# A change to a kernel

A Trainium2 kernel in raw Bass. Each change is traced through the code before it is run; then its result is given, and at the end why.

## The inputs

From the reference program:

~~~python
D_MODEL = 1024
BATCH = 1
SEQ = 256
DEPTH = 2
N_BRANCH = 4
MIX_W = 256
SGU_GROUPS = 4
SGU_CHUNK = 128
N_Q_HEADS = 4
N_KV_HEADS = 2
HEAD_DIM = 64
WINDOW = 128
ROT_DIM = HEAD_DIM // 4
ROPE_THETA = 500000.0
SHORT_CONV = 3
CONFORMER_CONV = 31
N_GROUPS = 4
EXPERTS_PER_GROUP = 4
N_EXPERTS = N_GROUPS * EXPERTS_PER_GROUP
TOP_K = 2
D_EXPERT = 256
EPS = 1e-6
IN_WIDTHS = (MIX_W, MIX_W,
             N_Q_HEADS * HEAD_DIM, N_KV_HEADS * HEAD_DIM, N_KV_HEADS * HEAD_DIM,
             MIX_W, MIX_W, MIX_W,
             MIX_W, MIX_W)
D_IN = sum(IN_WIDTHS)
kernel_name = 'hybrid_gated_branches_hier_moe'
_drawn_inputs = setup_inputs
def setup_inputs(seed: int = 0) -> dict:
    key = jax.random.key(seed)
    ks = jax.random.split(key, 32)
    L = DEPTH
    f32 = jnp.float32
    def nrm(k, shape, scale):
        return jax.random.normal(k, shape, dtype=f32) * scale
    def gain(k, shape):
        return 1.0 + nrm(k, shape, 0.02)
    return {
        'x': nrm(ks[0], (BATCH, SEQ, D_MODEL), 1.0),
        'positions': jnp.broadcast_to(jnp.arange(SEQ, dtype=jnp.int32)[None], (BATCH, SEQ)),
        'norm1_g': gain(ks[1], (L, D_MODEL)),
        'w_in': nrm(ks[2], (L, D_MODEL, D_IN), D_MODEL ** -0.5),
        'sgu_ln_g': gain(ks[3], (L, MIX_W)),
        'sgu_ln_b': nrm(ks[4], (L, MIX_W), 0.02),
        'sgu_w': nrm(ks[5], (L, SGU_GROUPS, SGU_CHUNK, SGU_CHUNK), SGU_CHUNK ** -0.5),
        'sgu_b': gain(ks[6], (L, SGU_GROUPS, SGU_CHUNK)),
        'q_norm_g': gain(ks[7], (L, HEAD_DIM)),
        'k_norm_g': gain(ks[8], (L, HEAD_DIM)),
        'sinks': nrm(ks[9], (L, N_Q_HEADS), 0.5),
        'conv3_w': nrm(ks[10], (L, SHORT_CONV, MIX_W), SHORT_CONV ** -0.5),
        'conv31_w': nrm(ks[11], (L, CONFORMER_CONV, MIX_W), CONFORMER_CONV ** -0.5),
        'conv31_b': nrm(ks[12], (L, MIX_W), 0.02),
        'cnorm_g': gain(ks[13], (L, MIX_W)),
        'cnorm_b': nrm(ks[14], (L, MIX_W), 0.02),
        'w_branch': nrm(ks[15], (L, N_BRANCH, MIX_W, D_MODEL), MIX_W ** -0.5),
        'w_gate': nrm(ks[16], (L, D_MODEL, N_BRANCH * D_MODEL), D_MODEL ** -0.5),
        'b_gate': nrm(ks[17], (L, N_BRANCH * D_MODEL), 0.02),
        'w_o': nrm(ks[18], (L, D_MODEL, D_MODEL), D_MODEL ** -0.5),
        'norm2_g': gain(ks[19], (L, D_MODEL)),
        'w_group': nrm(ks[20], (L, D_MODEL, N_GROUPS), D_MODEL ** -0.5),
        'b_group': nrm(ks[21], (L, N_GROUPS), 0.01),
        'w_expert': nrm(ks[22], (L, D_MODEL, N_EXPERTS), D_MODEL ** -0.5),
        'b_expert': nrm(ks[23], (L, N_EXPERTS), 0.01),
        'w_e_gate': nrm(ks[24], (L, N_EXPERTS, D_MODEL, D_EXPERT), D_MODEL ** -0.5),
        'w_e_up': nrm(ks[25], (L, N_EXPERTS, D_MODEL, D_EXPERT), D_MODEL ** -0.5),
        'w_e_down': nrm(ks[26], (L, N_EXPERTS, D_EXPERT, D_MODEL), D_EXPERT ** -0.5),
    }
def setup_inputs(seed=0):
    import zlib
    import numpy as np
    out = dict(_drawn_inputs(seed))
    spreads = {}
    factors = {'sgu_ln_g': 20.708,
     'sgu_ln_b': 13.836,
     'q_norm_g': 4.017,
     'k_norm_g': 6.623,
     'sinks': 69.518,
     'cnorm_g': 12.097,
     'cnorm_b': 12.986,
     'b_gate': 3.25,
     'b_group': 90.123,
     'b_expert': 20.924,
     'sgu_b': 5.951,
     'norm2_g': 3.518}
    for name, (base, spread) in spreads.items():
        noise = np.random.default_rng([zlib.crc32(name.encode()), seed]).standard_normal(out[name].shape)
        drawn = base * np.exp(spread * noise) if base else spread * noise
        out[name] = __import__('jax').numpy.asarray(drawn.astype(out[name].dtype))
    for name, factor in factors.items():
        out[name] = (out[name] * factor).astype(out[name].dtype)
    return out
~~~

## The kernel

This version passes the check below. Parts that the changes do not touch are left out, as marked.

~~~python
from contextlib import ExitStack
import numpy as np
import concourse.bass as bass
from concourse import mybir
F32 = mybir.dt.float32
F32R = mybir.dt.float32r
I32 = mybir.dt.int32
ALU = mybir.AluOpType
ACT = mybir.ActivationFunctionType
AX = mybir.AxisListType.X
P = 128
EPS = 1e-6
# ... lines 13 to 18 left out
def trunk(nc, x_in, positions, norm1_g, w_in, sgu_ln_g, sgu_ln_b, sgu_w, sgu_b, q_norm_g, k_norm_g, sinks,
          conv3_w, conv31_w, conv31_b, cnorm_g, cnorm_b, w_branch, w_gate, b_gate, w_o,
          norm2_g, w_group, b_group, w_expert, b_expert, w_e_gate, w_e_up, w_e_down, out):
    DEPTH, D, D_IN = w_in.shape
    SEQ = x_in.shape[1]
    T = SEQ // P
    KT = D // P
    NBR, MIX = w_branch.shape[1], w_branch.shape[2]
    CT = MIX // P
# ... lines 28 to 35 left out
    NG = w_group.shape[2]
# ... lines 37 to 71 left out
    with ExitStack() as ctx:
# ... lines 73 to 80 left out
        a_hi = sb("a_hi", [P, 2048], F32R)
        a_lo = sb("a_lo", [P, 2048], F32R)
# ... lines 83 to 85 left out
        y_lo = sb("y_lo", [P, NBR, CT * SEQ], F32R)
# ... lines 87 to 97 left out
        g2 = sb("g2", [P, KT])
# ... lines 99 to 113 left out
        ident = sb("ident", [P, P])
        ones = sb("ones", [P, P])
# ... lines 116 to 124 left out
        warm = sb("warm", [1, 1])
# ... lines 126 to 144 left out
        r1 = take(24 * T).rearrange("p (i t) -> p i t", t=T)
# ... lines 146 to 148 left out
        cwf = take(NG * 18).rearrange("p (g m) -> p g m", g=NG)
# ... lines 150 to 153 left out
        cnt = take(4 * NG).rearrange("p (i g) -> p i g", g=NG)
        pr = take(T * NE).rearrange("p (t g e) -> p t g e", t=T, g=NG)
        cmr = sb("cmr", [P, T, 18], F32R)
        tab_f = sb("tab_f", [P, 3, 8])
        tab = sb("tab", [P, 3, 8], I32)
        h_hi = a_hi[:, :].rearrange("p (k s) -> p k s", k=KT)
        h_lo = a_lo[:, :].rearrange("p (k s) -> p k s", k=KT)
        xt_hi = a_hi[:, :].rearrange("p (k t s) -> p t k s", t=T, k=KT)
        xt_lo = a_lo[:, :].rearrange("p (k t s) -> p t k s", t=T, k=KT)
        g_hi = y_lo[:, 2:4, :].rearrange("p a s -> p (a s)").rearrange("p (k s) -> p k s", k=KT)
        g_lo = y_hi[:, 2:4, :].rearrange("p a s -> p (a s)").rearrange("p (k s) -> p k s", k=KT)
        z_hi, z_lo = a_hi[:, 0:1024], a_lo[:, 0:1024]
        flat_g = gates[:, :, :, :, :].rearrange("p h n f s -> p (h n f s)")
        xg = flat_g[:, 0:4096].rearrange("p (k s) -> p k s", k=KT)
        sq_dump = flat_g[:, 4096:6144].rearrange("p (t d) -> p t d", t=T)
        sil = flat_g[:, 6144:6144 + 512].rearrange("p (b f) -> p b f", b=2)
        hid = flat_g[:, 6656:6656 + 512].rearrange("p (b f) -> p b f", b=2)
        diag = flat_g[:, 7168:7168 + SEQ].rearrange("p (t s) -> p t s", t=T)
        qkv = flat_g[:, 6144:7168].rearrange("p (t n) -> p t n", t=T)
        qk_t = flat_g[:, 7168:7936].rearrange("p (t n) -> p t n", t=T)
        sel = y_hi[:, 0:2, :].rearrange("p a s -> p (a s)").rearrange("p (t s) -> p t s", t=T)
        sel_t = a_hi[:, 1024:1024 + SEQ]
        hd_hi = y_lo[:, 0, :].rearrange("p (b f s) -> p b f s", b=2, f=FT)
        hd_lo = y_lo[:, 1, :].rearrange("p (b f s) -> p b f s", b=2, f=FT)
# ... lines 178 to 189 left out
        posb = y_tmp[:, SEQ:2 * SEQ]
        yc_out = c_gate[:, :, :].rearrange("p c s -> p (c s)")
        dn = [y_tmp[:, 0:SEQ], y_tmp[:, SEQ:2 * SEQ], c_b[:, 0, :]]
        Y_BANKS = ((4, 5), (6, 7), (4, 5), (6, 7), (1, 2), (3, 0), (4, 5), (6, 7))
# ... lines 194 to 201 stand in the diff
        hi_done = sem("hi_done")
        split_done = sem("split_done")
# ... lines 204 to 211 left out
        def S(name):
            if name not in names:
                names[name] = sem(name)
            return names[name]
# ... lines 216 to 222 left out
            def do(self, ins):
                ins.then_inc(self.s, 1)
                self.n += 1
                self.eng.wait_ge(self.s, self.base + self.n)
# ... lines 227 to 234 left out
        def _(sp):
            for t in range(T):
                sp.dma_start(x[:, t, :], x_in[0, P * t:P * t + P, :]).then_inc(x_loaded[t], 16)
            sp.dma_start(posi[:, :], positions[0].rearrange("(t p) -> p t", p=P),
                         allow_slow_non_contiguous=True).then_inc(pos_loaded, 16)
            def norm_gains(l):
                sp.dma_start(g1[:, :], norm1_g[l].rearrange("(p c) -> p c", c=KT)).then_inc(par_g, 16)
            def mixer_parameters(l):
                sp.dma_start(lng[:, :], row(sgu_ln_g, l)).then_inc(par_a, 16)
                sp.dma_start(lnb[:, :], row(sgu_ln_b, l)).then_inc(par_a, 16)
                sp.dma_start(sgw[:, :, :], sgu_w[l].rearrange("g t s -> t g s")).then_inc(par_a, 16)
                sp.dma_start(sgb[:, :], sgu_b[l]).then_inc(par_a, 16)
                sp.dma_start(qg[:, :], row(q_norm_g, l)).then_inc(par_a, 16)
                sp.dma_start(kg[:, :], row(k_norm_g, l)).then_inc(par_a, 16)
                sp.dma_start(snk[:, :], row(sinks, l)).then_inc(par_a, 16)
                r = 0
                for w, k in ((conv31_w, K31), (conv31_b, 1), (cnorm_g, 1), (cnorm_b, 1), (conv3_w, K3)):
                    src = w[l] if k > 1 else w[l].unsqueeze(0)
                    sp.dma_start(rows[r:r + k, :], src).then_inc(par_a, 16)
                    r += k
                sp.dma_start(brow[0:BR, :], b_gate[l].rearrange("(r p) -> r p", p=P)).then_inc(par_a, 16)
                sp.dma_start(brow[BR:BR + KT, :], norm2_g[l].rearrange("(c p) -> c p", p=P)).then_inc(par_a, 16)
            def row(w, l):
                return w[l].unsqueeze(0).to_broadcast([P, w.shape[1]])
            def router_parameters(l):
                sp.dma_start(wr[:, :, 0:NG], w_group[l].rearrange("(c p) e -> p c e", p=P)).then_inc(par_r, 16)
                sp.dma_start(wr[:, :, NG:NR], w_expert[l].rearrange("(c p) e -> p c e", p=P)).then_inc(par_r, 16)
                sp.dma_start(rb[:, 0:NG], row(b_group, l)).then_inc(par_r, 16)
                sp.dma_start(rb[:, NG:NR], row(b_expert, l)).then_inc(par_r, 16)
                sp.dma_start(g2[:, :], norm2_g[l].rearrange("(p c) -> p c", c=KT)).then_inc(par_r, 16)
            def load(at, n, kind, i, h, l, e=None, table=False):
                slot = at.slot(n, RAW)
                sp.wait_ge(split_done, at.ring(n))
                if table:
                    sp.wait_ge(S("tab_ready"), l + 1)
                dst = raw[:, slot, :]
                for j in range(DMAS):
# ... lines 272 to 299 left out
                    sp.dma_start(d, s).then_inc(landed[slot], 16)
# ... lines 301 to 307 left out
            sp.wait_ge(S("tab_zero"), 1)
            for l in range(DEPTH):
                before = sp.value_load(tab[0:1, 0, 7:8], min_val=0, max_val=DEPTH * (NG + 1)) if l else 0
# ... lines 311 to 313 left out
                with sp.Fori(0, NG - 1) as g:
                    at = At(l, before + g, True)
                    for n, (kind, i, h) in enumerate(units_m):
                        load(at, n, kind, i, h, l, g * EPG + i, table=n == NM - 1)
                npass = sp.value_load(tab[0:1, 0, 6:7], min_val=NG, max_val=NG + 1)
                with sp.Fori(NG - 1, npass) as p:
                    g = sp.value_load(tab[0:1, 0, bass.ds(p, 1)], min_val=0, max_val=NG - 1)
                    at = At(l, before + p, True)
# ... lines 322 to 324 left out
                first_units(At(l + 1, before + npass, False), nxt)
                if l < DEPTH - 1:
# ... lines 327 to 333 stand in the diff
                sp.dma_start(out[0, P * t:P * t + P, :], x[:, t, :]).then_inc(stored, 16)
            sp.wait_ge(par_a, 16 * 14 * DEPTH)
            sp.wait_ge(par_g, 16 * DEPTH)
            sp.wait_ge(par_r, 16 * 5 * DEPTH)
            sp.wait_ge(stored, 16 * T)
        @block.gpsimd
        def _(pool):
# ... lines 341 to 346 left out
            step(g.memset(ones[:, :], 1.0))
            step(g.memset(ident[:, :], 0.0))
# ... lines 349 to 398 left out
        def _(act):
            a = nc.scalar
            def hi(at, n):
                slot = at.slot(n, RAW)
                act.wait_ge(landed[slot], at.landed(n))
                act.wait_ge(unit_used, at.ring(n))
                w = width(n, at.moe)
                a.activation(w_hi[:, at.slot(n, PART), 0:w], raw[:, slot, 0:w], ACT.Copy).then_inc(hi_done, 1)
            def used(at, n):
                act.wait_ge(unit_used, at.unit(n) + PART + 1)
            def pass_tokens(half, slot):
                a.activation(g_hi[:, 4 * half:4 * half + 4, :], xg[:, 4 * half:4 * half + 4, bass.ds(slot, P)],
                             ACT.Copy).then_inc(S("gp_hi"), 1)
# ... lines 412 to 421 left out
            for l in range(DEPTH):
                act.wait_ge(par_g, 16 * (l + 1))
                for k in range(KT):
# ... lines 425 to 427 left out
                    a.activation(h_hi[:, k, :], bank[4 + k % 4][:, 256 * (k // 4):256 * (k // 4) + 256], ACT.Identity,
                                 scale=g1[:, k:k + 1]).then_inc(S("h_hi_done"), 1)
                before = act.value_load(tab[0:1, 0, 7:8], min_val=0, max_val=DEPTH * (NG + 1)) if l else 0
# ... lines 431 to 488 left out
                a.activation(st[:, 4, :, :].rearrange("p t h -> p (t h)"), st[:, 3, :, :].rearrange("p t h -> p (t h)"),
                             ACT.Exp).then_inc(S("exp_done"), 1)
# ... lines 491 to 516 left out
                a.activation(dn[1], dn[1], ACT.Exp, scale=-0.5).then_inc(S("dr0_done"), 1)
                act.wait_ge(S("dx_done"), l + 1)
                for c in range(CT):
                    a.activation(d_sig[:, c, :], d_acc[:, c, :], ACT.Silu, bias=cols[:, c, K31 + 2:K31 + 3],
                                 scale=cols[:, c, K31 + 1:K31 + 2]).then_inc(S("yd_done"), 1)
# ... lines 522 to 549 left out
                at = At(l, before, True)
                hi(at, 0)
                def square_mid(t, h):
# ... lines 553 to 560 stand in the diff
                    a.activation(xr[:, t, 0:4, :].rearrange("p c s -> p (c s)"), bank[X_BANKS[t][0]][:, :],
# ... lines 562 to 591 stand in the diff
                        act.wait_ge(unit_used, at.unit((1, 3, 6, 9)[e]) + PART + 1)
                        if not first and e == 0:
                            act.wait_ge(S("rcur_done"), PP)
                        a.activation(sil[:, e % 2, :], bank[6 + e % 2][:, 0:F], ACT.Silu,
                                     scale=rslot[:, 0:1] if first else rcur).then_inc(S("sil_done"), 1)
                    def hidden(e):
# ... lines 598 to 605 stand in the diff
                    hi(at, 5)
                    hidden(0)
                    hi(at, 6)
# ... lines 609 to 618 left out
                    pass_tokens(0, next_slot)
                    pass_tokens(1, next_slot)
                    act.wait_ge(S("sil_done"), EPG * PP + EPG)
                    hi(ahead, 0)
                    a.activation(rcur, rslot[:, tile_next], ACT.Copy).then_inc(S("rcur_done"), 1)
                    hidden(3)
                    hi(ahead, 1)
                    for h in range(2):
                        if h == 0:
                            act.wait_ge(S("y_bank"), PP + 1)
# ... lines 629 to 634 left out
                with act.Fori(1, npass) as p:
                    tile_next = act.value_load(tab[0:1, 1, bass.ds(p + 1, 1)], min_val=0, max_val=NG - 1)
# ... lines 637 to 643 left out
        def _(dve):
            v = nc.vector
            step = Steps(dve, dve_step)
            def lo(at, n):
                slot, part = at.slot(n, RAW), at.slot(n, PART)
                dve.wait_ge(hi_done, at.unit(n) + 1)
                w = width(n, at.moe)
                v.tensor_tensor(w_lo[:, part, 0:w], raw[:, slot, 0:w], w_hi[:, part, 0:w].bitcast(F32),
                                ALU.subtract).then_inc(split_done, 1)
            def pass_low(passes, half, slot):
                dve.wait_ge(S("gp_hi"), 2 * passes + half + 1)
                k = slice(4 * half, 4 * half + 4)
                v.tensor_tensor(g_lo[:, k, :], xg[:, k, bass.ds(slot, P)], g_hi[:, k, :].bitcast(F32),
                                ALU.subtract).then_inc(S("gp_lo"), 1)
# ... lines 658 to 704 left out
            for l in range(DEPTH):
                for k in range(KT):
                    dve.wait_ge(S("h_hi_done"), KT * l + k + 1)
                    v.scalar_tensor_tensor(out=h_lo[:, k, :], in0=bank[4 + k % 4][:, 256 * (k // 4):256 * (k // 4) + 256],
                                           scalar=g1[:, k:k + 1], in1=h_hi[:, k, :].bitcast(F32),
                                           op0=ALU.mult, op1=ALU.subtract).then_inc(S("h_lo_done"), 1)
                before = dve.value_load(tab[0:1, 0, 7:8], min_val=0, max_val=DEPTH * (NG + 1)) if l else 0
# ... lines 712 to 856 left out
                for i, (src, n) in enumerate(((u_t[:, :], 0), (yc_out, 2))):
                    dve.wait_ge(S("y_hi_done"), 4 * l + i + 1)
                    v.tensor_tensor(y_lo[:, n, :], src, y_hi[:, n, :].bitcast(F32), ALU.subtract).then_inc(S("y_lo_done"), 1)
# ... lines 860 to 864 left out
                v.tensor_tensor(y_lo[:, 1, :], bank[6][:, :], y_hi[:, 1, :].bitcast(F32), ALU.subtract).then_inc(S("y_lo_done"), 1)
                lo(at, 24)
                dve.wait_ge(S("dvar_done"), l + 1)
                v.tensor_scalar(dn[0], bank[5][:, 0:SEQ], 1.0 / MIX, EPS, ALU.mult, ALU.add).then_inc(S("dv_done"), 1)
# ... lines 869 to 873 left out
                v.tensor_tensor(d_acc[:, :, :], d_acc[:, :, :], bc(dn[1], [P, CT, SEQ], 1), ALU.mult).then_inc(S("dx_done"), 1)
                dve.wait_ge(S("y_hi_done"), 4 * (l + 1))
                v.tensor_tensor(y_lo[:, 3, :], d_sig[:, :, :].rearrange("p c s -> p (c s)"),
                                y_hi[:, 3, :].bitcast(F32), ALU.subtract).then_inc(S("y_lo_done"), 1)
                lo(at, 25)
                def merged_low(k):
                    dve.wait_ge(S("m_hi_done"), KT * l + k + 1)
                    v.tensor_tensor(h_lo[:, k, :], prod[:, k % 2, 2, :], h_hi[:, k, :].bitcast(F32),
                                    ALU.subtract).then_inc(S("m_lo_done"), 1)
# ... lines 883 to 923 left out
                at_m = At(l, before, True)
                goh, gm = r4[:, 3], r1[:, 0]
                rk, ov, pos = r1[:, 11], r1[:, 14], r1[:, 17]
                small_ps = bank[small_bank]
# ... lines 928 to 933 left out
                                    ALU.add).then_inc(S("n2_ms"), 1)
                def turned(t):
# ... lines 936 to 945 stand in the diff
                    step.do(v.scalar_tensor_tensor(out=lg[:, t, :], in0=small_ps[:, LG[t]:LG[t] + NR],
                                                   scalar=rs2[:, t:t + 1], in1=rb[:, :], op0=ALU.mult, op1=ALU.add))
# ... lines 948 to 950 left out
                    step.do(v.tensor_reduce(r1[:, 1, t:t + 1], r4[:, 0, t, :], AX, ALU.max))
                    v.tensor_scalar(goh[:, t, :], r4[:, 0, t, :], r1[:, 1, t:t + 1], None,
                                    ALU.is_equal).then_inc(S("goh_done"), 1)
                def place(t):
                    dve.wait_ge(S("rank_done"), T * l + t + 1)
                    step.do(v.tensor_tensor(r4[:, 8, t, :], small_ps[:, RANK[t]:RANK[t] + NG], goh[:, t, :], ALU.mult))
                    step.do(v.tensor_reduce(pos[:, t:t + 1] if t == 0 else rk[:, t:t + 1], r4[:, 8, t, :], AX, ALU.add))
                def select(t):
                    v.tensor_scalar(sel[:, t, :], iota[:, :], pos[:, t:t + 1], None, ALU.is_equal).then_inc(S("sel_done"), 1)
                dve.wait_ge(S("o_half"), l + 1)
                add_mid(0, 0)
                add_mid(0, 1)
# ... lines 963 to 981 stand in the diff
                wi = lambda i: bc(widx[:, i, :], [P, T, NG], 1)
# ... lines 983 to 996 stand in the diff
                    step.do(v.tensor_reduce(m, val, AX, ALU.max))
                    step.do(v.tensor_tensor(dst, val, b4(m), ALU.is_equal))
# ... lines 999 to 1017 stand in the diff
                step.do(v.tensor_tensor(r1[:, 20, :], r1[:, 19, :], r1[:, 8, :], ALU.mult))
                step.do(v.tensor_tensor(r1[:, 19, :], r1[:, 19, :], r1[:, 10, :], ALU.mult))
                step.do(v.tensor_tensor(r1[:, 20, :], r1[:, 20, :], r1[:, 10, :], ALU.mult))
                step.do(v.tensor_tensor(r4[:, 9], oh1, b4(r1[:, 19, :]), ALU.mult))
                step.do(v.tensor_tensor(r4[:, 10], oh2, b4(r1[:, 20, :]), ALU.mult))
                step.do(v.tensor_tensor(r4[:, 9], r4[:, 9], r4[:, 10], ALU.add))
                step.do(v.tensor_tensor(cmf[:, :, 4:8], r4[:, 9], b4(ov), ALU.mult))
                v.tensor_tensor(cmf[:, :, 0:4], r4[:, 9], cmf[:, :, 4:8], ALU.subtract).then_inc(S("cmf_done"), 1)
                v.tensor_copy(cmr[:, :, 16], rs2[:, :]).then_inc(S("cm_hi_done"), 1)
                dve.wait_ge(S("cmf_done"), l + 1)
                v.tensor_copy(cmr[:, :, 0:8], cmf[:, :, :]).then_inc(S("cm_hi_done"), 1)
# ... lines 1029 to 1038 stand in the diff
                step.do(v.tensor_tensor(rslot, cwf[:, :, 16], cwf[:, :, 17], ALU.add))
                step.do(v.tensor_scalar(rslot, rslot, float(D ** 0.5), None, ALU.mult))
                v.tensor_tensor(cwt[:, :, :].rearrange("p (m g) e -> p m g e", m=2),
# ... lines 1042 to 1048 stand in the diff
                    step.do(v.tensor_reduce(tab_f[:, 0, NG:NG + 1], cnt[:, 2, :], AX, ALU.add))
                    step.do(v.tensor_reduce(tab_f[:, 1, NG:NG + 1], cnt[:, 3, :], AX, ALU.add))
                    step.do(v.tensor_scalar(tab_f[:, 2, NG:NG + 1], tab_f[:, 1, NG:NG + 1], float(NG), None, ALU.add))
                    step.do(v.tensor_reduce(tab_f[:, 0, 6:7], cnt[:, 1, :], AX, ALU.add))
# ... lines 1053 to 1056 left out
                dve.wait_ge(S("posb_read"), l + 1)
                cwf2 = cwt.rearrange("p q e -> p (q e)")
                def expert_pass(at, PP, tile, tile_next, cw, first):
                    def hidden(e):
                        dve.wait_ge(S("sil_done"), EPG * PP + e + 1)
                        w = cwf2[:, e:e + 1] if first else cwf2[:, bass.ds(cw * EPG + e, 1)]
# ... lines 1063 to 1065 left out
                    def hidden_lo(e):
                        dve.wait_ge(S("hd_hi_done"), EPG * PP + e + 1)
                        v.tensor_tensor(hd_lo[:, e % 2, :, :].rearrange("p f s -> p (f s)"), bank[6 + e % 2][:, 0:F],
                                        hd_hi[:, e % 2, :, :].rearrange("p f s -> p (f s)").bitcast(F32),
                                        ALU.subtract).then_inc(S("hd_lo_done"), 1)
                    lo(at, 3)
                    hidden(0)
                    if first:
# ... lines 1074 to 1083 left out
                    lo(at, 9)
                    lo(at, 10)
# ... lines 1086 to 1093 stand in the diff
                    lo(ahead, 1)
                    if not first:
                        dve.wait_ge(S("scattered"), PP)
                    v.tensor_scalar(sel_t, posb[:, :], icol[:, tile], None, ALU.is_equal)
                    for h in range(2):
                        dve.wait_ge(S("z_hi_done"), 2 * PP + h + 1)
                        last = v.tensor_tensor(z_lo[:, 512 * h:512 * h + 512], bank[4 + h][:, :],
                                               z_hi[:, 512 * h:512 * h + 512].bitcast(F32), ALU.subtract)
                    last.then_inc(S("selt_done"), 1)
                expert_pass(at, before, slice(0, 1), P, 0, True)
# ... lines 1104 to 1106 left out
                with dve.Fori(1, npass) as p:
                    tile = dve.value_load(tab[0:1, 1, bass.ds(p, 1)], min_val=0, max_val=NG - 1)
                    tile_next = dve.value_load(tab[0:1, 1, bass.ds(p + 1, 1)], min_val=0, max_val=NG - 1)
# ... lines 1110 to 1113 left out
                for i in range(4):
                    if i == 0:
                        dve.wait_ge(S("scat_half"), l + 1)
                    elif i == 2:
                        dve.wait_ge(S("scattered"), before + npass)
# ... lines 1119 to 1123 left out
        def _(pe):
            mm = nc.tensor.matmul
# ... lines 1126 to 1144 left out
            for l in range(DEPTH):
# ... lines 1146 to 1153 left out
                before = pe.value_load(tab[0:1, 0, 7:8], min_val=0, max_val=DEPTH * (NG + 1)) if l else 0
# ... lines 1155 to 1349 left out
                def logits(t, part):
                    pe.wait_ge(S("xr_dve" if part else "xr_act"), T * l + t + 1)
                    for c in range(4 * part, 4 * part + 4):
                        last = mm(bank[small_bank][:, LG[t]:LG[t] + NR], xr[:, t, c, :], wrs[:, c, :], start=c == 0,
# ... lines 1354 to 1356 left out
                def rank(t):
                    ps = bank[small_bank][:, RANK[t]:RANK[t] + NG]
                    pe.wait_ge(S("goh_done"), T * l + t + 1)
                    if t:
                        for i in range(T):
                            mm(bank[small_bank][:, COUNT:COUNT + NG], ones[:, :], r4[:, 3, i, :], start=i == 0,
                               stop=i == T - 1)
                    mm(ps, ones[0:1, :], icol[0:1, :], start=True, stop=False)
                    if t:
                        mm(ps, ones[:, :], r4[:, 3, 0, :], start=False, stop=False)
                    mm(ps, below[:, :], r4[:, 3, t, :], start=False, stop=True).then_inc(S("rank_done"), 1)
                def gather(t, k):
                    for i in range(2):
                        last = mm(bank[GT_BANKS[k]][:, :], (xt_hi, xt_lo)[i][:, t, k, :], sel[:, t, :],
                                  start=t == 0 and i == 0, stop=t == T - 1 and i == 1)
                    return last
                pe.wait_ge(S("y_evac"), 16 * l + 10)
                for k in range(6):
                    project_half(0, k)
# ... lines 1376 to 1398 left out
                        last.then_inc(unit_used, 1)
                rank(0)
# ... lines 1401 to 1407 stand in the diff
                for k in range(3, 5):
                    gather(0, k)
                rank(1)
# ... lines 1411 to 1430 stand in the diff
                    pe.wait_ge(S("g_act"), KT * (l + 1))
                    pe.wait_ge(S("cw_read"), l + 1)
                    pe.wait_ge(S("posb_read"), l + 1)
                    for i in range(4):
                        mm(bank[i][:, :], zero[:, 0:P], zero[:, P:P + 512], start=True, stop=False, skip_group_check=True)
                def scatter(final=False):
                    for i in range(4):
# ... lines 1438 to 1440 left out
                        for zz in (z_hi, z_lo):
                            last = mm(bank[i][:, :], sel_t[:, P * t:P * t + P], zz[:, 512 * h:512 * h + 512],
                                      start=False, stop=zz is z_lo, skip_group_check=True)
                    last.then_inc(S("scattered"), 1)
                G = [g_hi, g_lo]
# ... lines 1446 to 1453 stand in the diff
                            k = 4 * h + c
                            last = three(bank[6 + e % 2][:, :].rearrange("p (w f) -> p w f", w=2), both(G, k),
                                         [w[:, :, c, :] for w in wp], k == 0, k == KT - 1)
                        last.then_inc(unit_used, 1)
                    def hidden_tp(e):
                        pe.wait_ge(S("hid_done"), EPG * PP + e + 1)
                        for f in range(FT):
                            last = tp(bank[6 + e % 2][:, P * f:P * f + P], hid[:, e % 2, P * f:P * f + P], ident[:, :])
                        last.then_inc(S("hid_tp"), 1)
# ... lines 1463 to 1468 stand in the diff
                                last.then_inc(S("y_bank"), 1)
                            for f in range(FT):
                                last = three(bank[4 + h][:, :], both(HD_, e % 2, f), both(wp, f, slice(512 * h, 512 * h + 512)),
# ... lines 1472 to 1480 stand in the diff
                    if not first:
                        pe.wait_ge(S("selt_done"), PP)
                    down(0, 4)
                    gate_up(2, 0, 5)
                    hidden_tp(1)
                    gate_up(2, 1, 6)
                    down(1, 7)
                    gate_up(3, 0, 8)
                    hidden_tp(2)
                    gate_up(3, 1, 9)
                    down(2, 10)
                    hidden_tp(3)
                    if first:
# ... lines 1494 to 1502 left out
                pe.wait_ge(S("selt_done"), before + npass)
# ... lines 1504 to 1520 left out
~~~

## The check

Each version is built for the chip and then run in the instruction-level simulator with its race detector on. The run must end, and the outputs must be finite and agree with the reference within bounds. A version can fail by a data race, a semaphore race, a deadlock, NaN or inf, wrong values, a read of memory that it has not written, or a refusal by the build. The simulator fills memory that was never written with NaN and refuses most reads of bytes that still belong to an earlier tile. The race detector takes semaphore waits and drains, with what follows from them, as order. Queue order serves between TensorE's matmuls and transposes, except in the row-tile case below; on another engine it does not order a compute instruction's write after an earlier compute instruction's read, whatever the distance. It also counts as data races, when nothing orders them, two engines on one PSUM bank and 32-partition quadrant, reads included; two matmuls from different row tiles of one tiling mode into one bank and quadrant; and two Pool instructions in which different Q7 cores both read or both write the same 16 partitions, the cores being counted from each operand's start partition. A wait on an engine's compute instruction covers its earlier compute instructions. Most reads of SBUF or PSUM bytes last written under another tensor's name are refused, padding included.

## Change 1, to the kernel above

~~~diff
--- before.py
+++ after.py
@@ -194,8 +194,8 @@
         Y_AFTER = {2: 0, 3: 1, 6: 2, 7: 3}
         O_BANKS = ((1, 2), (3, 0))
         X_BANKS = ((6, 7), (4, 5))
-        GT_BANKS = (2, 6, 7, 3, 0, 4, 5, 2)
-        small_bank = 1
+        GT_BANKS = (6, 7, 2, 3, 0, 4, 5, 1)
+        small_bank, cw_bank = 1, 2
         LG, RANK, COUNT, POSB = (0, 32), (64, 68), 72, 256
         bank = [ctx.enter_context(nc.psum_tensor(f"bank{i}", [P, 512], F32)) for i in range(8)]
         landed = [sem(f"landed{i}") for i in range(RAW)]
@@ -327,7 +327,7 @@
                     sp.wait_ge(S("x_mid"), 4 * (l + 1))
                     norm_gains(nxt)
                     mixer_parameters(nxt)
-                    sp.wait_ge(S("gp_hi"), 2 * (before + l) + 2)
+                    sp.wait_ge(S("g_act"), KT * (l + 1))
                     router_parameters(nxt)
             for t in range(T):
                 sp.wait_ge(S("x_out"), 2 * T * (DEPTH - 1) + 2 * t + 2)
@@ -553,8 +553,8 @@
                     act.wait_ge(S("x_mid"), 4 * l + 2 * t + h + 1)
                     a.activation(sq_dump[:, t, 512 * h:512 * h + 512], x[:, t, 512 * h:512 * h + 512], ACT.Square,
                                  accum_out=ss2[:, t, h:h + 1]).then_inc(S("n2_ssq"), 1)
-                def rows_hi(t):
-                    a.activation(xt_hi[:, t, :, :], x[:, t, :].rearrange("q (p c) -> q c p", c=KT),
+                def rows_hi(t, s0, s1):
+                    a.activation(xt_hi[:, t, :, s0:s1], x[:, t, KT * s0:KT * s1].rearrange("q (p c) -> q c p", c=KT),
                                  ACT.Copy).then_inc(S("xt_hi_done"), 1)
                 def turned(t):
                     act.wait_ge(S("xr_t"), 4 * l + 2 * t + 1)
@@ -562,30 +562,43 @@
                                  ACT.Copy).then_inc(S("xr_act"), 1)
                 square_mid(0, 0)
                 square_mid(0, 1)
-                rows_hi(0)
+                rows_hi(0, 0, P)
                 turned(0)
                 hi(at, 1)
                 square_mid(1, 0)
+                rows_hi(1, 0, P // 2)
                 turned(1)
                 a.activation(warm[:, 0:1], ones[0:1, 0:1], ACT.Exp)
                 square_mid(1, 1)
-                rows_hi(1)
+                rows_hi(1, P // 2, P)
                 hi(at, 2)
+                hi(at, 3)
                 act.wait_ge(S("gd_done"), l + 1)
                 a.activation(r4[:, 2, :, :].rearrange("p t g -> p (t g)"), r4[:, 1, :, :].rearrange("p t g -> p (t g)"),
                              ACT.Exp).then_inc(S("ge_done"), 1)
                 act.wait_ge(par_r, 16 * 5 * (l + 1))
-                for k in range(KT):
+                def first_tokens(k):
                     act.wait_ge(S("g_tp"), KT * l + k + 1)
+                    a.activation(g_hi[:, k, :], bank[GT_BANKS[k]][:, 0:P], ACT.Identity,
+                                 scale=g2[:, k:k + 1]).then_inc(S("g0_hi"), 1)
+                def keep_tokens(k):
+                    act.wait_ge(S("g0_lo"), KT * l + k + 1)
                     a.activation(xg[:, k, :], bank[GT_BANKS[k]][:, :], ACT.Identity,
                                  scale=g2[:, k:k + 1]).then_inc(S("g_act"), 1)
-                    if k == 4:
-                        act.wait_ge(S("g_act"), KT * l + 4)
-                        pass_tokens(0, 0)
-                        act.wait_ge(S("dm_done"), l + 1)
-                        a.activation(r1[:, 8, :], r1[:, 7, :], ACT.Exp).then_inc(S("x2_done"), 1)
-                act.wait_ge(S("g_act"), KT * (l + 1))
-                pass_tokens(1, 0)
+                for k in range(4):
+                    first_tokens(k)
+                keep_tokens(0)
+                first_tokens(4)
+                keep_tokens(1)
+                for k in range(5, KT):
+                    first_tokens(k)
+                act.wait_ge(S("dm_done"), l + 1)
+                a.activation(r1[:, 8, :], r1[:, 7, :], ACT.Exp).then_inc(S("x2_done"), 1)
+                keep_tokens(2)
+                keep_tokens(3)
+                a.activation(warm[:, 0:1], ones[0:1, 0:1], ACT.Silu)
+                for k in range(4, KT):
+                    keep_tokens(k)
                 def expert_pass(at, PP, tile_next, next_slot, first):
                     ahead = At(l, PP + 1, True)
                     def silu(e):
@@ -598,8 +611,8 @@
                         act.wait_ge(S("hid_tp"), EPG * PP + e + 1)
                         a.activation(hd_hi[:, e % 2, :, :].rearrange("p f s -> p (f s)"), bank[6 + e % 2][:, 0:F],
                                      ACT.Copy).then_inc(S("hd_hi_done"), 1)
-                    a.activation(warm[:, 0:1], ones[0:1, 0:1], ACT.Silu)
-                    hi(at, 3)
+                    if not first:
+                        hi(at, 3)
                     hi(at, 4)
                     act.wait_ge(S("cw_read"), l + 1)
                     silu(0)
@@ -936,10 +949,10 @@
                     dve.wait_ge(S("xr_t"), 4 * l + 2 * t + 2)
                     v.tensor_copy(xr[:, t, 4:8, :].rearrange("p c s -> p (c s)"),
                                   bank[X_BANKS[t][1]][:, :]).then_inc(S("xr_dve"), 1)
-                def rows_lo(t):
-                    dve.wait_ge(S("xt_hi_done"), T * l + t + 1)
-                    v.tensor_tensor(xt_lo[:, t, :, :], x[:, t, :].rearrange("q (p c) -> q c p", c=KT),
-                                    xt_hi[:, t, :, :].bitcast(F32), ALU.subtract).then_inc(S("xt_lo_done"), 1)
+                def rows_lo(n, t, s0, s1):
+                    dve.wait_ge(S("xt_hi_done"), 3 * l + n + 1)
+                    v.tensor_tensor(xt_lo[:, t, :, s0:s1], x[:, t, KT * s0:KT * s1].rearrange("q (p c) -> q c p", c=KT),
+                                    xt_hi[:, t, :, s0:s1].bitcast(F32), ALU.subtract).then_inc(S("xt_lo_done"), 1)
                 def choose_group(t):
                     dve.wait_ge(S("lg_done"), T * l + t + 1)
                     dve.wait_ge(S("n2_rs"), T * l + t + 1)
@@ -963,19 +976,19 @@
                 lo(at_m, 0)
                 mean_square(0)
                 turned(0)
-                lo(at_m, 1)
+                rows_lo(0, 0, 0, P)
                 dve.wait_ge(S("o_part"), l + 1)
                 add_mid(1, 0)
-                rows_lo(0)
                 choose_group(0)
                 step.do(v.memset(ov[:, 0:1], 0.0))
+                lo(at_m, 1)
                 used(NA - 1)
                 add_mid(1, 1)
                 place(0)
                 select(0)
                 mean_square(1)
                 turned(1)
-                rows_lo(1)
+                rows_lo(1, 1, 0, P // 2)
                 choose_group(1)
                 dve.wait_ge(S("goh_done"), T * (l + 1))
                 b4 = lambda ap: bc(ap, [P, T, NG], 2)
@@ -983,14 +996,14 @@
                 v.tensor_tensor(r4[:, 1], lg[:, :, 0:NG], b4(gm), ALU.subtract).then_inc(S("gd_done"), 1)
                 step.do(v.tensor_tensor(lq[:, :, :], widx[:, 3:5, :], bc(goh[:, 1, :], [P, 2, NG], 1), ALU.mult))
                 step.do(v.tensor_reduce(r1[:, 12, :], lq[:, :, :], AX, ALU.add))
+                rows_lo(2, 1, P // 2, P)
                 place(1)
                 step.do(v.tensor_scalar(ov[:, 1:2], rk[:, 1:2], r1[:, 12, 0:1], None, ALU.is_ge))
                 step.do(v.tensor_scalar(r1[:, 16, 1:2], rk[:, 1:2], -2.0, r1[:, 12, 1:2], ALU.mult, ALU.add))
                 step.do(v.scalar_tensor_tensor(out=pos[:, 1:2], in0=r1[:, 16, 1:2], scalar=ov[:, 1:2], in1=rk[:, 1:2],
                                                op0=ALU.mult, op1=ALU.add))
+                step.do(v.tensor_copy(cnt[:, 0, :], small_ps[:, COUNT:COUNT + NG]))
                 select(1)
-                for t in range(T):
-                    v.tensor_scalar(diag[:, t, :], ident[:, :], pos[:, t:t + 1], None, ALU.mult).then_inc(S("diag_done"), 1)
                 at = at_m
                 el = lg[:, :, NG:NR].rearrange("p t (g e) -> p t g e", g=NG)
                 def first_max(dst, val, m, i):
@@ -999,19 +1012,30 @@
                     step.do(v.tensor_tensor(dst, dst, wi(0), ALU.mult))
                     step.do(v.tensor_reduce(r1[:, i, :], dst, AX, ALU.max))
                     step.do(v.tensor_tensor(dst, dst, b4(r1[:, i, :]), ALU.is_equal))
+                def first_low(k):
+                    dve.wait_ge(S("g0_hi"), KT * l + k + 1)
+                    v.scalar_tensor_tensor(out=g_lo[:, k, :], in0=bank[GT_BANKS[k]][:, 0:P], scalar=g2[:, k:k + 1],
+                                           in1=g_hi[:, k, :].bitcast(F32), op0=ALU.mult,
+                                           op1=ALU.subtract).then_inc(S("g0_lo"), 1)
                 step.do(v.tensor_tensor(pr, el, bc(goh, [P, T, NG, EPG], 3), ALU.mult))
                 ein, oh1, e2, oh2 = r4[:, 4], r4[:, 5], r4[:, 6], r4[:, 7]
                 step.do(v.tensor_reduce(ein, pr.rearrange("p t g e -> p t e g"), AX, ALU.add))
                 first_max(oh1, ein, r1[:, 3], 4)
+                first_low(0)
+                first_low(1)
                 step.do(v.scalar_tensor_tensor(out=e2, in0=oh1, scalar=NEG, in1=ein, op0=ALU.mult, op1=ALU.add))
                 first_max(oh2, e2, r1[:, 5], 6)
                 v.tensor_tensor(r1[:, 7, :], r1[:, 5, :], r1[:, 3, :], ALU.subtract).then_inc(S("dm_done"), 1)
+                first_low(2)
+                first_low(3)
                 dve.wait_ge(S("ge_done"), l + 1)
                 step.do(v.tensor_reduce(r1[:, 9, :], r4[:, 2], AX, ALU.add))
                 step.do(v.reciprocal(r1[:, 10, :], r1[:, 9, :]))
-                step.do(v.tensor_copy(cnt[:, 0, :], small_ps[:, COUNT:COUNT + NG]))
+                for k in range(4, KT):
+                    first_low(k)
                 step.do(v.tensor_scalar(cnt[:, 1, :], cnt[:, 0, :], float(P), None, ALU.is_gt))
-                pass_low(before + l, 0, 0)
+                for t in range(T):
+                    v.tensor_scalar(diag[:, t, :], ident[:, :], pos[:, t:t + 1], None, ALU.mult).then_inc(S("diag_done"), 1)
                 dve.wait_ge(S("x2_done"), l + 1)
                 step.do(v.tensor_scalar(r1[:, 18, :], r1[:, 8, :], 1.0, None, ALU.add))
                 step.do(v.reciprocal(r1[:, 19, :], r1[:, 18, :]))
@@ -1029,10 +1053,9 @@
                 dve.wait_ge(S("cm_hi_done"), 2 * (l + 1))
                 v.tensor_tensor(cmr[:, :, 17], rs2[:, :], cmr[:, :, 16].bitcast(F32), ALU.subtract).then_inc(S("cm_lo_done"), 1)
                 v.tensor_tensor(cmr[:, :, 8:16], cmf[:, :, :], cmr[:, :, 0:8].bitcast(F32), ALU.subtract).then_inc(S("cm_lo_done"), 1)
-                pass_low(before + l, 1, 0)
                 lo(at, 2)
                 dve.wait_ge(S("cw_done"), l + 1)
-                step.do(v.tensor_copy(cwf[:, :, :], small_ps[:, 0:NG * 18].rearrange("p (g n) -> p g n", g=NG)))
+                step.do(v.tensor_copy(cwf[:, :, :], bank[cw_bank][:, 0:NG * 18].rearrange("p (g n) -> p g n", g=NG)))
                 step.do(v.tensor_tensor(cwt[:, :, :].rearrange("p (m g) e -> p g m e", m=2),
                                         cwf[:, :, 0:8].rearrange("p g (m e) -> p g m e", m=2),
                                         cwf[:, :, 8:16].rearrange("p g (m e) -> p g m e", m=2), ALU.add))
@@ -1042,7 +1065,7 @@
                                 cwt[:, :, :].rearrange("p (m g) e -> p m g e", m=2),
                                 rslot.unsqueeze(1).unsqueeze(3).to_broadcast([P, 2, NG, EPG]),
                                 ALU.mult).then_inc(S("cw_read"), 1)
-                v.tensor_copy(posb[:, :], small_ps[:, POSB:POSB + SEQ]).then_inc(S("posb_read"), 1)
+                v.tensor_copy(posb[:, :], bank[cw_bank][:, POSB:POSB + SEQ]).then_inc(S("posb_read"), 1)
                 def pass_table():
                     step.do(v.tensor_tensor(cnt[:, 2, :], cnt[:, 1, :], widx[:, 1, :], ALU.mult))
                     step.do(v.tensor_tensor(cnt[:, 3, :], cnt[:, 1, :], widx[:, 2, :], ALU.mult))
@@ -1086,8 +1109,8 @@
                     hidden_lo(2)
                     lo(at, 11)
                     hidden(3)
-                    pass_low(PP + l + 1, 0, tile_next)
-                    pass_low(PP + l + 1, 1, tile_next)
+                    pass_low(PP, 0, tile_next)
+                    pass_low(PP, 1, tile_next)
                     hidden_lo(3)
                     ahead = At(l, PP + 1, True)
                     lo(ahead, 0)
@@ -1401,7 +1424,7 @@
                 turn(1, 1)
                 pe.wait_ge(S("sel_done"), T * l + 1)
                 logits(1, 0)
-                pe.wait_ge(S("xt_lo_done"), T * l + 1)
+                pe.wait_ge(S("xt_lo_done"), 3 * l + 1)
                 for k in range(3):
                     gather(0, k)
                 logits(1, 1)
@@ -1411,20 +1434,20 @@
                 for k in range(5, 7):
                     gather(0, k)
                 pe.wait_ge(S("sel_done"), T * (l + 1))
-                pe.wait_ge(S("xt_lo_done"), T * (l + 1))
+                pe.wait_ge(S("xt_lo_done"), 3 * (l + 1))
                 for k in range(KT):
                     if k == KT - 1:
-                        pe.wait_ge(S("g_act"), KT * l + 1)
                         gather(0, k)
                     gather(1, k).then_inc(S("g_tp"), 1)
                 def combine_weights():
                     pe.wait_ge(S("diag_done"), T * (l + 1))
                     pe.wait_ge(S("cm_lo_done"), 2 * (l + 1))
-                    mm(bank[small_bank][:, POSB:POSB + SEQ], ones[:, :], diag[:, :, :].rearrange("p t s -> p (t s)"),
+                    pe.wait_ge(S("g_act"), KT * l + 3)
+                    mm(bank[cw_bank][:, POSB:POSB + SEQ], ones[:, :], diag[:, :, :].rearrange("p t s -> p (t s)"),
                        start=True, stop=True)
                     for g in range(NG):
                         for t in range(T):
-                            last = mm(bank[small_bank][:, 18 * g:18 * g + 18], sel[:, t, P * g:P * g + P], cmr[:, t, :],
+                            last = mm(bank[cw_bank][:, 18 * g:18 * g + 18], sel[:, t, P * g:P * g + P], cmr[:, t, :],
                                       start=t == 0, stop=t == T - 1)
                     last.then_inc(S("cw_done"), 1)
                 def clear_sums():
@@ -1446,8 +1469,12 @@
                 HD_ = [hd_hi, hd_lo]
                 def expert_pass(at, PP, first):
                     def gate_up(e, h, n):
-                        if e == 0:
-                            pe.wait_ge(S("gp_lo"), 2 * (PP + l) + h + 1)
+                        if first and e == 0:
+                            pe.wait_ge(S("g0_lo"), KT * l + 4 * h + 4)
+                        elif e == 0:
+                            pe.wait_ge(S("gp_lo"), 2 * (PP - 1) + h + 1)
+                        if first and h == 0 and e < 2:
+                            pe.wait_ge(S("g_act"), KT * l + e + 1)
                         ready(at, n)
                         wp = parts(at, n, "p (w c f) -> p w c f", w=2, c=4)
                         for c in range(4):
@@ -1463,6 +1490,8 @@
                     def down(e, n):
                         ready(at, n)
                         pe.wait_ge(S("hd_lo_done"), EPG * PP + e + 1)
+                        if first and e == 0:
+                            pe.wait_ge(S("g_act"), KT * l + 7)
                         wp = parts(at, n, "p (c m) -> p c m", c=FT)
                         for h in range(2):
                             if e == EPG - 1 and h == 1:
@@ -1472,9 +1501,9 @@
                                              e == 0 and f == 0, e == EPG - 1 and f == FT - 1)
                         last.then_inc(unit_used, 1)
                     gate_up(0, 0, 0)
+                    gate_up(0, 1, 1)
                     if first:
                         combine_weights()
-                    gate_up(0, 1, 1)
                     gate_up(1, 0, 2)
                     hidden_tp(0)
                     gate_up(1, 1, 3)
~~~

### Trace

1. Hunks in order.
- `GT_BANKS` becomes (6,7,2,3,0,4,5,1); `cw_bank = 2` is new.
- SP gates `router_parameters` on `g_act` 8(l+1) instead of `gp_hi`.
- `rows_hi` takes a column range and runs three times per layer, on `xt_hi` (`a_hi`).
- ACT: `rows_hi(1, 0, P // 2)` moves ahead of `turned(1)` and `square_mid(1, 1)`; `hi(at, 3)` moves earlier; `first_tokens` and `keep_tokens` replace the copy and `pass_tokens` (`g0_hi`, `g0_lo`, `g_act`).
- ACT `expert_pass`: the Silu warm-up moves out and `hi(at, 3)` becomes conditional.
- DVE: `rows_lo` is split in three; `lo(at_m, 1)`, the `cnt` copy and `diag` move; `first_low` is new; the combine results are read from bank 2.
- `pass_low` and `gp_lo` counts drop the per-layer term.
- PE: `xt_lo_done` counts change, the `g_act` wait in gather goes, combine uses bank 2, and `gate_up` and `down` get new waits; combine follows `gate_up(0,1)`.

2. Bank 1 as the last gather bank. `gather(0, 7)` starts a new group in `small_bank`. Its remaining readers are `lg`, `place(0)`, `place(1)` and the `cnt` copy of COUNT. The `cnt` copy now stands in `step.do` before `select(1)`, and PE runs `pe.wait_ge(S("sel_done"), T * (l + 1))` first. That wait covers DVE's earlier reads. POSB and the combine products no longer live in bank 1. Closed.

3. Other gather banks. k=0,1,2 use 6,7,2 where the old order was 2,6,7 in the same three calls; k=3..6 keep 3,0,4,5. Each bank has one open group, started by t=0, i=0 and continued by t=1. The same set is released at the same program point, so no new reader of the banks' earlier contents appears.

4. First tokens, with l=0. ACT waits `g_tp` k+1, writes `g_hi[:, k]`, then increments `g0_hi`. DVE waits `g0_hi` k+1, reads the same bank, writes `g_lo[:, k]`, then increments `g0_lo`. `keep_tokens(k)` waits `g0_lo` k+1 before ACT reads the bank again. ACT and DVE are therefore never on one bank together. k=0, k=4 and k=7 all run alike. The operand `in0` is the single PSUM tensor and `g_hi` is in SBUF, which is legal.

5. Can this block deadlock? ACT's first four `first_tokens` need only `g_tp`, which now waits on no `g_act`. `keep_tokens(0)` needs `g0_lo` 1, which DVE gives after `first_max(oh1, ...)`. `dm_done` comes after `first_low(1)`; ACT waits for it after `first_tokens(7)`. `ge_done` was signalled earlier. `keep_tokens(2)` needs `first_low(2)`, which follows `dm_done`. No cycle appears.

6. PE reuse of gathered banks. Bank 6 is `keep_tokens(0)`, and `gate_up` e=0 waits `g_act` 1. Bank 7 waits 2. Bank 2 is k=2, and combine waits 3. Banks 4 and 5 are k=5,6, and `down(0)` waits 7. Banks 0..3 are cleared after `g_act` 8. In layer 1 the base is 8, so the counts shift together. These close on the printed waits.

7. `gp_hi` counts. The first-pass `pass_tokens` calls are gone, so pass PP adds two. `pass_low(PP, ...)` waits 2*PP+1 and 2*PP+2, and a later pass waits `gp_lo` 2*(PP-1)+h+1. They agree. For SP, `g_act` 8(l+1) implies `g0_lo` 8(l+1), so DVE's and ACT's reads of `g2` are finished before it is reloaded.

8. `hi(at, 3)` before the first tokens. It waits `unit_used` for `at.ring(3)`. The definitions of `PART` and `ring` are left out. From `at.unit(n) + PART + 1` meaning "used", a ring wait that frees the PART slot needs unit 3-PART used. With PART of 4 or more that is an attention unit; with 3 or less it would be MoE unit 0 or later, whose `gate_up` needs `g0_lo`, which needs ACT's later `first_tokens`: a deadlock. The printed lines do not fix PART, so this stays open.

9. Indices of the split rows. `x[:, 1, 0:512]` rearranged with c=8 gives [128, 8, 64], matching `xt_hi[:, 1, :, 0:64]`. `square_mid(1, 0)` has waited `x_mid` 4l+3, so that half of x is final. Reading x is safe. The counts 3l+1, 3l+2 and 3l+3 match three increments.

10. What does `xt_hi[:, 1, :, 0:64]` overwrite? `xt_hi` is `a_hi` viewed "p (k t s)", so for each k it is `a_hi` columns 256k+128 to 256k+191. `h_hi` is the same `a_hi` as "p (k s)", so these are tokens 128 to 191 of `h_hi[:, k]`. `merged_low` shows that `h_hi` and `h_lo` hold the merged branches, the operand of the output projection. The projection for t=1 reads tokens 128 to 255 for every output half.

11. Is that projection over when ACT writes? DVE waits `o_part`, runs `add_mid(1, 0)`, and only later does `used(NA - 1)` and `add_mid(1, 1)`. So x half (1,1) completes with the last attention unit, after `o_part`. Its matmuls read `h_hi[:, k, 128:256]`. Previously `rows_hi(1)` followed `square_mid(1, 1)`, which waits `x_mid` 4l+4 and thus `used(NA - 1)`. Now the first half follows only `x_mid` 4l+3.

12. Could another ACT wait cover it? `turned(0)` waits `xr_t` 4l+1, from PE's `turn(0, 0)`. In the PE code the last visible `last.then_inc(unit_used, 1)` is followed by `rank(0)`, then `turn(1, 1)`. `rank(0)` needs `goh_done`, hence `logits(0, ...)`, so the t=0 turns stand in the left-out lines before that point. DVE also runs `choose_group(0)` before `used(NA - 1)`. That places the turns of t=0 amid the projection, and `turned(0)` does not prove its end.

13. `hi(at, 1)` waits `ring(1)`, meaning unit 1-PART used. That is the last attention unit only for PART of 2 or less, and then step 8's `hi(at, 3)` would wait for unit 1 and hang. With PART of 3 or more, unit NA-1 may still be running. `turned(1)` now stands after the write. No printed wait orders ACT's write after PE's reads, and engines are ordered only by semaphores, as the Trainium skill's architecture page states.

14. DVE's part is safe: `rows_lo(1, 1, 0, P // 2)` follows `used(NA - 1)`, so `xt_lo` is not written early. The fault is in `a_hi` alone.

15. Weighing. The write-after-read on `a_hi` by `rows_hi(1, 0, P // 2)` against the (1,1) projection is met in layer 0, before the gather, and the detector needs no bad timing to see it. The possible hang from `hi(at, 3)` depends on an unseen PART and would come later. The left-out PE lines 1376 to 1398 are the main doubt. The forecast is a data race.

Verdict before the run: it fails with a data race (chance of passing: 14 in 100).

### Result

The version failed with a data race.

~~~text
RaceCondition: Single-core race (core 0)
READ(a_hi) without proper synchronization with prior op WRITE(a_hi) which is Activation instruction #126, but this READ is only synchronized with Activation instructions through #123.
Prior Instruction I-1336 : ACT Activation out=[dt.float32r@a_hi_set+128:[[2048, 128], [256, 8], [1, 64]]] in=[dt.float32@x_set+1024:[[2048, 128], [1, 8], [8, 64]], 0, 1, 0] func=ActivationFunctionType.Copy  update:S[xt_hi_done]++1
Current Instruction I-5942 :  PE Matmult out=[dt.float32@bank0_set:[[512, 128], [1, 512]]] in=[dt.float32r@w_hi_set+4608:[[8192, 128], [1, 512]], dt.float32r@a_hi_set+1152:[[2048, 128], [1, 128]]] start_tensor_calc=False stop_tensor_calc=False tile_size=(128, 128) tile_position=(0, 0) 
~~~

## Trying a fix

Steps 10 and 11 found it. ACT's write I-1336 starts at `a_hi` column 128, tokens 128 to 191; PE's read I-5942 starts at 1152 = 4*256 + 128, the same tokens at k=4. The write needs `x_mid` 4l+4, which `square_mid(1, 1)` already awaits.

~~~diff
--- before.py
+++ after.py
@@ -567,8 +567,8 @@
                 hi(at, 1)
                 square_mid(1, 0)
-                rows_hi(1, 0, P // 2)
                 turned(1)
                 a.activation(warm[:, 0:1], ones[0:1, 0:1], ACT.Exp)
                 square_mid(1, 1)
+                rows_hi(1, 0, P // 2)
                 rows_hi(1, P // 2, P)
                 hi(at, 2)
~~~

`x_mid` 4l+4 follows DVE's `used(NA - 1)`, so both halves of `rows_hi` come after the projection's reads. The order and number of `xt_hi_done` increments stay, and DVE's `add_mid(1, 1)` waits on neither, so no cycle appears. Step 8's doubt shrinks: the message's 8192-element `w_hi` rows over 2048-element units make PART likely 4. What remains is a later fault that this race hid, in the gather, combine or first-pass waits. Chance of passing: 80 in 100.

The patched version passed the check.

The run confirms that `rows_hi(1, 0, P // 2)` behind `square_mid(1, 1)` closes the race, and that it hid no later fault that the check finds; the patched version was not run on a chip. The try's "the same tokens" is loose: the read takes tokens 128 to 255 at k=4, of which the write replaces 128 to 191. Its "needs `x_mid` 4l+4" is too strict: the write needs the end of the projection's reads of those tokens, and `x_mid` 4l+4 is one wait that implies it. The patch cures the fault, but gives up writing that half before the second half of x is final. `act.wait_ge(S("x_mid"), 4 * l + 4)` at the old place would give the same order (not run). The try rests on left-out lines for DVE's `used`, for `add_mid` and for the value of PART.

## Why change 1 failed

The rule is the architecture page's: engines run in parallel and only semaphores order them. `xt_hi` and `h_hi` are two views of `a_hi`, so a write through one has to wait for the last earlier read of the same bytes through the other. Before the change, standing behind `square_mid(1, 1)` supplied that wait. A chip could be harmed, since the matmul can multiply overwritten tokens (not run).

The trace in hindsight. The forecast was right. Steps 10 and 11 decided it.

Step 15's "write-after-read" is the order that the code needs; in the run the write came first, so the message names the read.

Steps 8, 12 and 13 rested on left-out lines. The patched version keeps `hi(at, 3)` in place, so the second fault feared in step 8 did not occur there. The message settles step 12's doubt: the projection read is not ordered with the write. Step 12's "last visible" increment of `unit_used` is only the last one before `rank(0)`; `gate_up` and `down` print later ones.

To carry over. When a write into a buffer that aliases another view is moved ahead of a wait, find the last read of the overwritten bytes through the old view and check that a wait still left before the write covers it.
